# A change to a kernel

A Trainium2 kernel in raw Bass. Each change is traced through the code before it is run; then its result is given, and at the end why.

## The inputs

From the reference program:

~~~python
D_MODEL = 1024
BATCH = 1
SEQ = 256
DEPTH = 1
HG_HEADS = 4
HG_DK = 128
HG_DV = 128
HG_KEY_WIDTH = HG_HEADS * HG_DK
HG_WIDTH = HG_HEADS * HG_DV
HG_CHUNK = 64
MB_HEADS = 8
MB_DH = 64
MB_WIDTH = MB_HEADS * MB_DH
MB_BLOCK = 256
MB_TOPK = 3
MB_QCHUNK = 16
REL_BUCKETS = 32
REL_MAX_DIST = 128
N_GROUPS = 4
EXPERTS_PER_GROUP = 8
N_EXPERTS = N_GROUPS * EXPERTS_PER_GROUP
TOP_K = 2
EXPERT_HIDDEN = 512
MOE_BLOCK = 128
DN_ALPHA = (2.0 * DEPTH) ** 0.25
DN_BETA = (8.0 * DEPTH) ** -0.25
NORM_EPS = 1e-5
IN_SIZES = (HG_KEY_WIDTH, HG_KEY_WIDTH, HG_WIDTH, HG_WIDTH, MB_WIDTH, MB_WIDTH, MB_WIDTH, D_MODEL, D_MODEL)
IN_COLS = sum(IN_SIZES)
DEPTH_2 = 2
FOX_HEADS = 8
FOX_HEAD_DIM = 64
DIFF_HEADS = 4
DIFF_HEAD_DIM = 64
DIFF_V_DIM = 2 * DIFF_HEAD_DIM
FOX_WIDTH = FOX_HEADS * FOX_HEAD_DIM
DIFF_WIDTH = DIFF_HEADS * DIFF_V_DIM
MIX_WIDTH = FOX_WIDTH + DIFF_WIDTH
D_FF = 2816
Q_BLOCK = 128
ROPE_THETA = 10000.0
FFN_RES_WEIGHT = 0.5
IN_COLS_2 = int(sum(IN_SPLITS))
def setup_inputs(seed=0):
    out = dict(first_inputs(seed))
    for name, value in second_inputs(seed + 1).items():
        if name != "x":
            out[name + "_2"] = value
    return out
def setup_inputs(seed=0):
    import zlib
    import numpy as np
    out = dict(_drawn_inputs(seed))
    spreads = {}
    factors = {'lb_logits': 3.875,
     'hg_norm_g': 2.798,
     'rel_bias': 3.114,
     'b_group': 4.058,
     'b_expert': 4.35,
     'ffn1_norm_2': 4.287,
     'lambda_q1_2': 4.528,
     'diff_subln_2': 17.005,
     'ffn2_norm_2': 5.815,
     'final_norm_2': 7.493,
     'mix_norm_2': 2.973,
     'lambda_q2_2': 3.714,
     'lambda_k2_2': 3.305}
    for name, (base, spread) in spreads.items():
        noise = np.random.default_rng([zlib.crc32(name.encode()), seed]).standard_normal(out[name].shape)
        drawn = base * np.exp(spread * noise) if base else spread * noise
        out[name] = __import__('jax').numpy.asarray(drawn.astype(out[name].dtype))
    for name, factor in factors.items():
        out[name] = (out[name] * factor).astype(out[name].dtype)
    return out
~~~

## The kernel

This version passes the check below. Parts that the changes do not touch are left out, as marked.

~~~python
import math
from contextlib import ExitStack
import numpy as np
import concourse.bass as bass
from concourse import mybir
F32 = mybir.dt.float32
F32R = mybir.dt.float32r
I32 = mybir.dt.int32
ALU = mybir.AluOpType
ACT = mybir.ActivationFunctionType
AX = mybir.AxisListType
P = 128
T = 256
TT = T // P
D = 1024
KB = D // P
# ... lines 17 to 20 left out
DH = 64
BUCKETS = 32
# ... lines 23 to 30 left out
D_FF = 2816
CHUNKS = D_FF // P
EPS = 1e-5
# ... lines 34 to 36 left out
SLOT = PER_SLOT * P
# ... lines 38 to 40 left out
PART_A = 16
# ... lines 42 to 44 left out
T_BLOCKS = 36
# ... lines 46 to 50 left out
WIN = 32
# ... lines 52 to 71 left out
LAYER_UNITS = len(MIX_ORDER)
LOCAL = T
SEEN = (slice(0, P), slice(P, 3 * P))
# ... lines 75 to 83 left out
    at, out = 0, {}
# ... lines 85 to 88 left out
PAIRS = KB // 2
# ... lines 90 to 93 left out
def projection_units():
    blocks = [("t", i) for i in range(0, T_BLOCKS, 2)]
# ... lines 96 to 117 left out
class Chain:
# ... lines 119 to 124 left out
    def mark(self, instruction):
        instruction.then_inc(self.sem, 1)
        self.n += 1
    def wait(self):
        self.eng.wait_ge(self.sem, self.n)
# ... lines 130 to 134 left out
def program(nc, x_in, first_w, moe_w, layer_w, consts_in, late_in, iota_in, params_in, rows_in, b_v_in, out):
    ctx = ExitStack()
    with ctx:
        def sb(name, shape, dt=F32):
            return ctx.enter_context(nc.sbuf_tensor(name, shape, dt))
# ... lines 140 to 149 left out
        def S(name):
            if name not in sems:
                sems[name] = ctx.enter_context(nc.semaphore(name))
            return sems[name]
# ... lines 154 to 159 left out
        params = sb("params", [P, p_n])
# ... lines 161 to 163 left out
        x_t = sb("x_t", [P, KB, T])
        h_t = sb("h_t", [P, KB, T])
        sq = sb("sq", [P, KB, T])
        stat = sb("stat", [P, 4, T])
        vtok, hid_vtok = overlaid("vtok", [P, TT, D], 0, {"hid_vtok": (4, 2, T)}, 0)
        probs, hid_probs = overlaid("probs", [P, 4, TT, T], 0, {"hid_probs": (4, 2, T)}, 0)
        probs_t, hid_probs_t = overlaid("probs_t", [P, 2, TT, T], 0, {"hid_probs_t": (2, 2, T)}, 0)
        small = sb("small", [P, 4, 4, TT])
        meta = sb("meta", [1, 2 * EXPERTS], I32)
# ... lines 173 to 181 stand in the diff
        decays = sb("decays", [P, 2, 4 * NSUB])
        r_tok = sb("r_tok", [P, TT])
        mean_tok = sb("mean_tok", [P, 2 * TT + 1])
        negmean, negmean_scaled, eps_col = mean_tok[:, 0:TT], mean_tok[:, TT:2 * TT], mean_tok[:, 2 * TT:]
# ... lines 186 to 208 left out
        mq, mk, grow, bias = one["mq"], one["mk"], one["grow"], one["bias"]
# ... lines 210 to 245 left out
        bank = ctx.enter_context(nc.psum_tensor("bank", [P, 8, 512], F32))
        ps = [bank[:, i, :] for i in range(8)]
# ... lines 248 to 289 left out
        def param(name, i, n=1, parts=P):
            at = p_at[name][0] + i
            return params[0:parts, at:at + n]
# ... lines 293 to 308 left out
        GATE_BANKS = (4, 6, 0, 2)
        FIRST_GATE_BANKS = (2, 0, 4, 6)
        DOWN_BANKS = (0, 2, 4, 6)
        FIRST_DOWN_BANKS = (4, 6, 0, 2)
# ... lines 313 to 354 left out
        def slot_width(q):
            n = q % LAYER_SLOTS
            if is_ffn(q):
                n = n if n < MIX_AT else n - FFN2_AT
# ... lines 359 to 365 stand in the diff
        def hi_of(q):
            return w_hi[:, q % HI_BUFS, :]
        def a_part(q):
            n = q % LAYER_SLOTS
            odd = has_b(q) and (n if n < MIX_AT else n - FFN2_AT) % 2
            return slice(0, KB * P if odd else PART_A * P if has_b(q) else slot_width(q))
# ... lines 372 to 388 left out
        ones, ident = const("ones"), const("ident")
# ... lines 390 to 393 left out
        def _(sp):
            def fill(m):
                half = slice(m % 2 * SLOT, (m % 2 + 1) * SLOT)
                sp.dma_start(moe_slot(m), moe_w[m // 2][:, half]).then_inc(pair_full[m // 2], 16)
            def slot_of(w, at):
                return w[bass.ds(at, 1)].rearrange("a p n -> (a p) n")
            sp.dma_start(x_t[:], x_in).then_inc(S("x_loaded"), 16)
            for n in range(FIRST_SLOTS):
                if n == 0:
# ... lines 403 to 405 left out
                    sp.dma_start(params[:], params_in).then_inc(S("params_loaded"), 16)
# ... lines 407 to 441 left out
            for i in range(2):
                sp.wait_ge(S(EXPERT_SLOT_USED[i]), before)
                half = slice(i * SLOT, (i + 1) * SLOT)
# ... lines 445 to 491 left out
            for p in range(PAIRS):
                pair = slice(2 * p, 2 * p + 2)
                sp.wait_ge(S("h_made"), p + 1)
                sp.dma_start(out[:, pair, :], h_t[:, pair, :]).then_inc(S("stored"), 16)
            sp.wait_ge(S("stored"), 16 * PAIRS)
        @block.gpsimd
        def _(pool):
            own = Chain(pool, S("pool_own"))
            pool.memset(h_t[:], 0.0).then_inc(S("band_p_zero"), 1)
# ... lines 501 to 509 left out
            pool.dma_start(bias, src).then_inc(S("bias_moved"), 16)
# ... lines 511 to 532 left out
            def squares_folded(value):
                for i in range(2):
                    pool.wait_ge(S("sq_ready"), PAIRS * value + 2 * i + 2)
                    a, b = sq[:, 4 * i:4 * i + 2, :], sq[:, 4 * i + 2:4 * i + 4, :]
                    pool.tensor_tensor(a, a, b, ALU.add).then_inc(S("sq_folded"), 1)
            def scaled(layer, f):
                for c in range(CHUNKS):
# ... lines 540 to 542 left out
                    pool.tensor_tensor(up, up, stat[:, 3, :], ALU.mult).then_inc(S("up_scaled"), 1)
            attention()
            pool.wait_ge(S("sq_ready"), 2)
            own(pool.tensor_tensor(sq[:, 0:2, :], sq[:, 0:2, :], sq[:, 2:4, :], ALU.add))
            pool.wait_ge(S("sq_ready"), 3)
            own(pool.tensor_tensor(sq[:, 0:2, :], sq[:, 0:2, :], sq[:, 4:6, :], ALU.add))
            pool.tensor_tensor(sq[:, 0, :], sq[:, 0, :], sq[:, 1, :], ALU.add).then_inc(S("folded"), 1)
            pool.wait_ge(S("wide_done"), PAIRS)
            pool.dma_start(iota, iota_in).then_inc(S("iota_loaded"), 16)
            pool.wait_ge(S("sum_ready"), 2)
# ... lines 553 to 556 left out
            for p in range(PAIRS):
                pair = slice(2 * p, 2 * p + 2)
                by = stat[:, 2:3, :].to_broadcast([P, 2, T])
                own.mark(pool.tensor_tensor(x_t[:, pair, :], x_t[:, pair, :], by, ALU.mult))
            own.wait()
            for p in range(PAIRS):
                pair = slice(2 * p, 2 * p + 2)
                shift = stat[:, 1:2, :].to_broadcast([P, 2, T])
                own.mark(pool.tensor_tensor(x_t[:, pair, :], x_t[:, pair, :], shift, ALU.add))
            own.wait()
            for k in range(KB):
# ... lines 568 to 578 stand in the diff
                    normalised(layer, n)
                squares_folded(3 * layer + 3)
                scaled(layer, 1)
        @block.tensor
        def _(pe):
            def half(bank, i, parts=P):
                return ps[bank][0:parts, i * T:(i + 1) * T]
            def spread_factor(bank, n):
                pe.wait_ge(S("factor_ready"), n + 1)
                for j in range(TT):
                    m = pe.matmul(ps[bank][:, T + j * P:T + (j + 1) * P], r_tok[:, j:j + 1].to_broadcast([P, P]), ident,
                                  start=True, stop=True)
                m.then_inc(S("factor_spread"), 1)
            def second_norm_sums():
                for p in range(PAIRS):
                    pe.wait_ge(S("x_updates"), PAIRS + p + 1)
# ... lines 595 to 621 stand in the diff
            def product(out_ap, a_hi, a_lo, b_hi, b_lo, start, stop, **flags):
                pe.matmul(out_ap, a_hi, b_hi, start=start, stop=False, **flags)
                pe.matmul(out_ap, a_hi, b_lo, start=False, stop=False, **flags)
                return pe.matmul(out_ap, a_lo, b_hi, start=False, stop=stop, **flags)
            def score(n):
# ... lines 627 to 630 left out
                for j in range(TT):
                    for unit in range(2):
                        rows_of = slice(DH * unit, DH * (unit + 1))
                        last = pe.matmul(ps[2 + unit][:, SEEN[j]], mq[rows_of, n, j * P:(j + 1) * P],
                                         mk[rows_of, n, 0:(j + 1) * P], start=True, stop=True)
                last.then_inc(S("score_done"), 1)
            def turn(n):
# ... lines 638 to 640 left out
                for unit in range(2):
                    for i in range(3):
                        last = pe.transpose(ps[6 + unit][:, i * P:(i + 1) * P],
                                            seen[:, 2 * (n % 2) + unit, i * P:(i + 1) * P], ident)
                last.then_inc(S("turned"), 1)
            def values(n):
# ... lines 647 to 652 left out
                for i in range(TT):
                    for unit in range(2):
                        at = 512 + (2 * n + unit) * DH
                        last = pe.matmul(ps[5][DH * unit:DH * (unit + 1), i * P:T], vtok[:, i, at:at + DH],
                                         seen_t[:, unit, i * T:(i + 1) * T - i * P], start=i == 0, stop=i == TT - 1,
                                         skip_group_check=True)
                last.then_inc(S("o_ready"), 1)
            def diagonal(d):
                pe.wait_ge(S("band_p_ready"), d + 1)
                for h in range(HG_HEADS):
                    last = pe.matmul(ps[4][WIN * h:WIN * (h + 1), 0:T], const("one_row")[:, WIN - 1 - d:2 * WIN - 1 - d],
                                     band_p[:, d % 2, h, :], start=d == 0, stop=d == SUB - 1)
                last.then_inc(S("band_done"), 1)
            def turn_band():
                pe.wait_ge(S("band_rows_ready"), 1)
                for j in range(TT):
                    last = pe.transpose(ps[4][:, j * P:(j + 1) * P], band_rows[:, j * P:(j + 1) * P], ident)
                last.then_inc(S("band_turned"), 1)
            def level(m):
# ... lines 672 to 677 left out
                for h in range(HG_HEADS):
                    if m == 3:
                        last = pe.matmul(ps[7][:, h * P:(h + 1) * P], k_hg[:, h, 0:P], q_hg[:, h, P:T],
                                         start=True, stop=True)
                    for j in range(TT if m < 3 else 0):
                        late_t = q_hg[:, h, j * P:(j + 1) * P].rearrange("p (c two l) -> p c two l", two=2, l=n)[:, :, 1, :]
                        at = (2 * h + j) * (P // 2)
                        last = pe.matmul(ps[(2, 3, 6)[m]][:, at:at + P // 2].rearrange("p (c l) -> p c l", l=n),
                                         k_hg[:, h, j * P:(j + 1) * P], late_t, start=True, stop=True)
                last.then_inc(S("level_done"), 1)
            def hg_out():
# ... lines 689 to 691 left out
                for h in range(HG_HEADS):
# ... lines 693 to 695 left out
                    last = pe.matmul(ps[bank][:, h % 2 * T + P:(h % 2 + 1) * T], vtok[:, 1, h * P:(h + 1) * P],
                                     hg_scores[:, h, 2, :], start=False, stop=True, skip_group_check=True)
                last.then_inc(S("hg_o_ready"), 1)
            def hg_sums():
                pe.wait_ge(S("hg_sq_ready"), 1)
                for n in range(HG_HEADS * TT):
                    last = pe.matmul(ps[3][:, n:n + 1], sq[:, n // 2, n % 2 * P:(n % 2 + 1) * P], ones[:, 0:1],
                                     start=True, stop=True)
                last.then_inc(S("hg_sum_ready"), 1)
            def hg_factors():
                pe.wait_ge(S("factor_ready"), 1)
                for n in range(HG_HEADS * TT):
                    last = pe.matmul(ps[6 + n // 4][:, n % 4 * P:(n % 4 + 1) * P],
# ... lines 709 to 863 left out
            def squares_summed(k):
                for j in range(TT):
                    m = pe.matmul(ps[1][:, j:j + 1], sq[:, k, j * P:(j + 1) * P], ones[:, 0:1],
                                  start=k == j == 0, stop=k == KB - 1, skip_group_check=True)
                return m
# ... lines 869 to 1001 left out
                expert(ROUNDS, held, held == LAST_EXPERTS - 1)
            pe.wait_ge(S("moe_done"), 1)
# ... lines 1004 to 1010 stand in the diff
                               start, stop, **flags)
            def block_ready(value, k):
                pe.wait_ge(S("h_ready"), FIRST_H + KB * (value - 1) + k + 1)
            def last_sums(p):
                pe.wait_ge(S("sq_ready"), PAIRS * (1 + 3 * LAYERS) + p + 1)
                for k in (2 * p, 2 * p + 1):
                    if k == KB - 1:
                        pe.wait_ge(S("sq_ready"), PAIRS * (2 + 3 * LAYERS) + 1)
# ... lines 1019 to 1021 left out
                if p == PAIRS - 1:
                    m.then_inc(S("sum_ready"), 1)
            def swiglu(layer, f):
                at = LAYER_SLOTS * layer + FFN2_AT * f
                first_chunk = CHUNKS * (2 * layer + f)
                value = 3 * layer + 1 + 2 * f
                gate_banks, down_banks = (FIRST_GATE_BANKS, FIRST_DOWN_BANKS) if value == 1 else (GATE_BANKS, DOWN_BANKS)
                def gate_up(c):
# ... lines 1030 to 1039 stand in the diff
                    for side, k in sorted(order, key=lambda n: n[1]) if c == 0 else order:
                        q, at_block = gate_up_place(at, c, side, k)
                        if k == 0 and (c % 3 == 1 or side == 0):
                            if c % 3 == 2 or c % 3 == 1 and side == 0:
                                pe.wait_ge(S("lo_b_ready"), b_parts(q))
                            else:
# ... lines 1046 to 1052 stand in the diff
                                  start=k == 0, stop=False, skip_group_check=True)
                        m = pe.matmul(half(first_bank + side, 0), lo_of(q)[:, cols], h_hi[:, k, :],
                                      start=False, stop=k == KB - 1, skip_group_check=True)
                        if c % 3 == 1 and side == 0 and k == KB - 1:
                            m.then_inc(S("b_used"), 1)
                    m.then_inc(S("b_used" if c % 3 == 2 else "a_used"), 1)
                def down(j):
# ... lines 1060 to 1063 left out
                    for c in range(CHUNKS):
# ... lines 1065 to 1067 left out
                        pe.matmul(halves(to), hi_of(q)[:, cols], hid_split(c), start=c == 0, stop=False,
                                  skip_group_check=True)
# ... lines 1070 to 1078 left out
            def mixer(layer):
# ... lines 1080 to 1154 left out
                def values(n):
# ... lines 1156 to 1159 left out
                    for i in range(TT):
                        of = slice(i * T, (i + 1) * T - i * P)
                        if n < 4:
                            m = pe.matmul(ps[6][:, i * P:T], vtok[:, i, 512 + n * P:512 + (n + 1) * P],
                                          pair_t[n % 2][:, 0, of], start=i == 0, stop=i == TT - 1,
                                          skip_group_check=True)
                        else:
                            for unit in range(2):
                                cols = (2 * (n - 4) + unit) * DH
                                m = pe.matmul(ps[6][DH * unit:DH * (unit + 1), i * P:T], vtok[:, i, cols:cols + DH],
                                              pair_t[n % 2][:, unit, of], start=i == 0, stop=i == TT - 1,
                                              skip_group_check=True)
# ... lines 1172 to 1180 left out
                def out_part(k):
                    q, side = at + LAYER_UNITS + k // 2, k % 2
# ... lines 1183 to 1186 left out
                    for j in range(KB):
# ... lines 1188 to 1191 left out
                        m = weight_product(half(MIXED_BANKS[j // 2], j % 2), q, (side * KB + j) * P,
                                           h_hi[:, k, :], h_lo[:, k, :], start=k == 0 and j % 2 == 0, stop=k == KB - 1,
                                           skip_group_check=True)
# ... lines 1195 to 1242 left out
            for layer in range(LAYERS):
                swiglu(layer, 0)
# ... lines 1245 to 1251 stand in the diff
            def root(name, value, out_ap, in_ap, told):
                act.wait_ge(S(name), value)
                act.activation(out_ap, in_ap, ACT.Sqrt).then_inc(S(told), 1)
            def squares(waited, value):
                for p in range(PAIRS):
                    act.wait_ge(S(waited), PAIRS * (value - 1) + p + 1)
                    settled(act)
                    pair = slice(2 * p, 2 * p + 2)
                    act.activation(sq[:, pair, :], x_t[:, pair, :], ACT.Square).then_inc(S("sq_ready"), 1)
# ... lines 1261 to 1291 left out
            for k in range(KB):
                if k == 4:
                    hi_third(0, 0)
                act.copy(wide_hi(k), x_t[:, k, :]).then_inc(S("h_hi_ready"), 1)
# ... lines 1296 to 1298 left out
            act.activation(lbs[:, 4:12], lbs[:, 4:12], ACT.Exp).then_inc(S("lb_exp"), 1)
# ... lines 1300 to 1320 left out
            def evacuate(u):
# ... lines 1322 to 1327 left out
                for side in range(2):
                    b = BLOCK_ORDER[i + side]
                    src, by = ps[bank][:, side * T:(side + 1) * T], param("b_in", b)
# ... lines 1331 to 1337 left out
                    elif b < 16:
                        m = act.activation(mq[:, b - 12, :], src, ACT.Identity, bias=lbs[:, 8 + b:9 + b],
                                           scale=DH ** -0.5)
# ... lines 1341 to 1446 left out
            def expert_pass(nth, passes_end=None):
# ... lines 1448 to 1452 left out
                act.activation(two["sg"], ps[0][:, 0:P], ACT.Silu).then_inc(S("moe_silu"), 1)
# ... lines 1454 to 1473 left out
            act.copy(lbs[:, 0:1], lbs[:, 4:5]).then_inc(S("moe_done"), 1)
# ... lines 1475 to 1486 left out
            def hi_parts(at, c):
                for q, part in parts_of(at, c):
                    if part == "a":
                        hi_a(q)
                    else:
                        hi_b(q)
            def square(p):
                pair = slice(2 * p, 2 * p + 2)
                act.activation(sq[:, pair, :], x_t[:, pair, :], ACT.Square).then_inc(S("sq_ready"), 1)
            def pair_hi(value, p):
                act.wait_ge(S("x_updates"), PAIRS * (1 + value) + p + 1)
# ... lines 1498 to 1501 left out
            def mixed_tokens_hi(value, q_before):
                for p in range(PAIRS):
                    act.wait_ge(S("x_updates"), PAIRS * (1 + value) + p + 1)
# ... lines 1505 to 1507 left out
            def norm_root(value, function):
                root("var_ready", 3 + value, stat[:, 0, :], stat[:, 1, :], "std_ready")
                act.activation(lbs[:, 1:2], lbs[:, 4:5], function)
            def table_for_root():
                act.activation(lbs[:, 2:3], lbs[:, 4:5], ACT.Sqrt)
            def swiglu(layer, f):
                at = LAYER_SLOTS * layer + FFN2_AT * f
                value = 3 * layer + 1 + 2 * f
                def copy_halves(c):
                    n = CHUNKS * (2 * layer + f) + c
                    first_bank = (GATE_BANKS if at else FIRST_GATE_BANKS)[c % 4]
# ... lines 1519 to 1521 left out
                    act.copy(gate_pair[:, n % 2], bank[:, first_bank:first_bank + 2, T:2 * T])\
                        .then_inc(S("halves_copied"), 1)
                if f:
                    mixed_tokens_hi(value, at - 1)
                    table_for_root()
# ... lines 1527 to 1546 stand in the diff
                        hi_a(at + GU_SLOTS + (0, 0, 1, 2)[c + 4 - CHUNKS])
                table_for_root()
                for j in range(KB):
# ... lines 1550 to 1556 left out
                    if j % 2:
# ... lines 1558 to 1560 left out
                        elif p < PAIRS - 1:
                            act.wait_ge(S("x_updates"), PAIRS * (2 + 3 * LAYERS) + p + 1)
                            square(p)
                            for k in (2 * p, 2 * p + 1):
                                m = act.activation(h_t[:, k, :], x_t[:, k, :], ACT.Copy, scale=param("final", k))
                            m.then_inc(S("gain_applied"), 1)
                if value == 3 * LAYERS:
# ... lines 1568 to 1575 stand in the diff
                m.then_inc(S("x_updates"), 1)
            def mixer(layer):
                at = LAYER_SLOTS * layer + MIX_AT
# ... lines 1579 to 1611 left out
                def mixed_hi(lo, hi):
                    act.copy(h_hi[:, lo:hi, :], h_t[:, lo:hi, :]).then_inc(S("mix_hi_ready"), 1)
# ... lines 1614 to 1621 left out
                act.activation(ffs[:, 4, :, :], ffs[:, 2, :, :], ACT.Ln, bias=1.0).then_inc(S("forget_log"), 1)
# ... lines 1623 to 1668 left out
                act.wait_ge(S("pair_out"), PAIRED * layer + 8)
                mixed_hi(7, 8)
                for q in (at + MIX_SLOTS, at + MIX_SLOTS + 1):
# ... lines 1672 to 1681 stand in the diff
                    .then_inc(S("h_hi_ready"), 1)
            for layer in range(LAYERS):
# ... lines 1684 to 1686 left out
            table_for_root()
            root("var_ready", 4 + 3 * LAYERS, r_tok[:], r_tok[:], "std_ready")
        @block.vector
        def _(dve):
            own = Chain(dve, S("dve_own"))
            tt, ts, stt = dve.tensor_tensor, dve.tensor_scalar, dve.scalar_tensor_tensor
            def over(a, n, where=1):
                v = a.unsqueeze(where)
                return v.to_broadcast([*v.shape[:where], n, *v.shape[where + 1:]])
# ... lines 1696 to 1733 left out
            def update(value, p, x_by, by, banks=(4, 5, 6, 7)):
# ... lines 1735 to 1740 left out
                m.then_inc(S("x_updates"), 1)
# ... lines 1742 to 1755 left out
            def ffn_update(value, at, p):
                a_part_used(dve, at + GU_SLOTS + 2 * p + 1)
                first_bank = (DOWN_BANKS if at else FIRST_DOWN_BANKS)[p]
                xb = x_t[:, 2 * p:2 * p + 2, :]
                own(stt(xb, bank[:, first_bank:first_bank + 2, 0:T], 0.5, xb, ALU.mult, ALU.add))
                stt(xb, bank[:, first_bank:first_bank + 2, T:2 * T], 0.5, xb, ALU.mult, ALU.add)\
                    .then_inc(S("x_updates"), 1)
            def last_update(at, k):
                a_part_used(dve, at + GU_SLOTS + k)
                to = DOWN_BANKS[k // 2] + k % 2
                own(stt(x_t[:, k, :], ps[to][:, 0:T], 0.5, x_t[:, k, :], ALU.mult, ALU.add))
                stt(x_t[:, k, :], ps[to][:, T:2 * T], 0.5, x_t[:, k, :], ALU.mult, ALU.add).then_inc(S("x_updates"), 1)
            def rms_factor(value):
                dve.wait_ge(S("sum_ready"), 4 + value)
                ts(stat[:, 1, :], half_of(norm_bank(value)), 1.0 / D, EPS, ALU.mult, ALU.add).then_inc(S("var_ready"), 1)
# ... lines 1771 to 1777 stand in the diff
                dve.wait_ge(S("h_hi_ready"), FIRST_H + KB * (value - 1) + k + 1)
                if value == 1:
                    stt(h_lo[:, k, :], h_t[:, k, :], first_bias[:, k:k + 1], h_hi[:, k, :].bitcast(F32),
                        ALU.add, ALU.subtract).then_inc(S("h_ready"), 1)
                    return
                stt(h_lo[:, k, :], x_t[:, k, :], norm_gain(value, k), h_hi[:, k, :].bitcast(F32),
                    ALU.mult, ALU.subtract).then_inc(S("h_ready"), 1)
            def lo_a(q, cols=None):
                if q >= LAYERS * LAYER_SLOTS:
                    return
                cols = cols or a_part(q)
                dve.wait_ge(S("hi_a_ready"), FIRST_SPLIT + q + 1)
                m = tt(lo_of(q)[:, cols], ring[:, PLACES[q % len(PLACES)], cols], hi_of(q)[:, cols].bitcast(F32),
                       ALU.subtract)
                if cols.stop == a_part(q).stop:
                    m.then_inc(S("lo_a_ready"), 1)
            def lo_b(q):
                if has_b(q) and q < LAYERS * LAYER_SLOTS:
                    cols = b_part(q)
                    dve.wait_ge(S("hi_b_ready"), b_parts(q))
                    tt(lo_of(q)[:, cols], ring[:, PLACES[q % len(PLACES)], cols], hi_of(q)[:, cols].bitcast(F32),
                       ALU.subtract).then_inc(S("lo_b_ready"), 1)
            def lo_parts(at, c):
                for q, part in parts_of(at, c):
                    if part == "a":
                        lo_a(q)
                    else:
                        lo_b(q)
            def factor_of_tokens(bank, sums, n):
                dve.wait_ge(S("sum_ready"), sums)
# ... lines 1808 to 1855 stand in the diff
                    lo_third(0, 0)
                dve.wait_ge(S("h_hi_ready"), k + 1)
                tt(wide_lo(k), x_t[:, k, :], wide_hi(k).bitcast(F32), ALU.subtract).then_inc(S("h_ready"), 1)
# ... lines 1859 to 1861 left out
            l0, l1 = param("lb", 0, 4), param("lb", 4, 4)
            own(tt(lbs[:, 0:4], l0, l1, ALU.max))
            dve.memset(eps_col, EPS)
            tt(lbs[:, 4:8], l0, lbs[:, 0:4], ALU.subtract)
            tt(lbs[:, 8:12], l1, lbs[:, 0:4], ALU.subtract).then_inc(S("lb_shifted"), 1)
# ... lines 1867 to 1876 stand in the diff
            own(tt(lbs[:, 12:16], lbs[:, 4:8], lbs[:, 8:12], ALU.mult))
# ... lines 1878 to 1884 stand in the diff
            dve.tensor_copy(bias_row[:, 0:T], ps[5][0:8, 0:T]).then_inc(S("bias_row_ready"), 1)
            split_lo(3)
            dve.wait_ge(S("proj_read"), 4)
            for h in range(HG_HEADS):
                ts(f_hg[:, h, :], f_hg[:, h, :], lbs[:, 16 + h:17 + h], lbs[:, 12 + h:13 + h], ALU.mult, ALU.add)
                m = ts(k_hg[:, h, :], k_hg[:, h, :], lbs[:, 16 + h:17 + h], None, ALU.mult)
# ... lines 1891 to 1939 left out
            def value_out(i):
# ... lines 1941 to 1946 left out
                tt(vtok[:, :, cols], halves(bank), over(b_v[:, cols], TT, 1), ALU.add).then_inc(S("v_read"), 1)
# ... lines 1948 to 1955 left out
            def hg_variance():
                dve.wait_ge(S("hg_sum_ready"), 1)
                ts(diff_stat, ps[3][:, 0:8], 1.0 / P, EPS, ALU.mult, ALU.add).then_inc(S("var_ready"), 1)
            def hg_reciprocal():
                dve.wait_ge(S("std_ready"), 1)
                dve.reciprocal(diff_stat, diff_stat).then_inc(S("factor_ready"), 1)
# ... lines 1962 to 2138 left out
            def picked_moved(nth):
# ... lines 2140 to 2148 left out
                tt(tokens, tokens, over(biases, WIN, 3), ALU.add).then_inc(S("picked_t_ready"), 1)
# ... lines 2150 to 2161 left out
            dve.tensor_reduce(passes_of, more_of, AX.X, ALU.add).then_inc(S("counts_ready"), 1)
            own.mark(stt(rank_of, ps[3][:, 0:TT * EXPERTS].rearrange("p (j n) -> p j n", j=TT), 1.0, assigned,
                         ALU.add, ALU.mult))
            own.wait()
# ... lines 2166 to 2189 left out
            dve.wait_ge(S("x_by_pool"), 1)
# ... lines 2191 to 2196 left out
                m.then_inc(S("lam_ready"), 1)
                tt(lams[:, 5:6], gain(layer, "subln", 0), lam_init(layer, 1), ALU.mult)
# ... lines 2199 to 2211 stand in the diff
                    dve.wait_ge(S("halves_copied"), n + 1)
                    both, sg, hid = gate_pair[:, n % 2], gate_pair[:, n % 2, 0, :], gate_pair[:, n % 2, 1, :]
                    tt(both, bank[:, first_bank:first_bank + 2, 0:T], both, ALU.add).then_inc(S("halves_summed"), 1)
                    dve.wait_ge(S("halves_summed"), n + 1)
# ... lines 2216 to 2222 stand in the diff
                    dve.wait_ge(S("silu_done"), n + 1)
                    dve.wait_ge(S("up_scaled"), n + 1)
# ... lines 2225 to 2228 left out
                for j in range(KB):
                    p = j // 2
                    if not at and j == 1:
                        dve.wait_ge(S("x_updates"), 3 * PAIRS)
                    if value == 3 * LAYERS and p == PAIRS - 1:
                        last_update(at, j)
                        dve.wait_ge(S("x_updates"), PAIRS * (2 + 3 * LAYERS) + j - KB // 2 + 2)
                        own.mark(ts(h_t[:, j, :], x_t[:, j, :], param("final", j), None, ALU.mult))
                    elif j % 2:
# ... lines 2238 to 2246 stand in the diff
                            if f:
                                lo_b(q)
# ... lines 2249 to 2251 left out
            def mixer(layer):
# ... lines 2253 to 2324 left out
                ts(stat[:, 2, :], stat[:, 3, :], DH ** -0.5, None, ALU.mult).then_inc(S("r_ready"), 1)
# ... lines 2326 to 2426 left out
    half = BUCKETS // 2
# ... lines 2428 to 2477 left out
    at = {}
# ... lines 2479 to 2481 left out
        at[name] = slice(first, first + n)
        first += n
    early, later = ("q", "f", "g"), ("mq", "mk", "ga", "gb")
    blocks = slots(flat(*[sub_blocks(w[:, at[n]]) for n in ("q", "f", "mq", "mk", "g", "ga", "gb")]), T_BLOCKS // 3)
# ... lines 2486 to 2532 left out
    params = np.concatenate([
        b_in, columns(i["lb_logits"][0]), columns(i["lb_logits"][1]), columns(i["hg_norm_g"][0]),
        columns(i["ln1_g"][0]), columns(i["ln1_b"][0]), columns(i["ln2_g"][0]), columns(i["ln2_b"][0]),
        rel, columns(i["final_norm_2"]), *per_layer], axis=1)
# ... lines 2537 to 2555 left out
~~~

## The check

Each version is built for the chip and then run in the instruction-level simulator with its race detector on. The run must end, and the outputs must be finite and agree with the reference within bounds. A version can fail by a data race, a semaphore race, a deadlock, NaN or inf, wrong values, a read of memory that it has not written, or a refusal by the build. The simulator fills memory that was never written with NaN and refuses most reads of bytes that still belong to an earlier tile.

## Change 1, to the kernel above

~~~diff
--- before.py
+++ after.py
@@ -173,9 +173,7 @@
         lbs = sb("lbs", [P, 24])
         negb_tile = sb("negb", [P, 12])
         negb = negb_tile[:, 0:4]
-        norm_cols = sb("norm_cols", [P, 4 * KB + 2])
-        gain_squared, gain_bias, gain_first, bias_squared = (norm_cols[:, KB * i:KB * (i + 1)] for i in range(4))
-        bias_sum, bias_mean = norm_cols[:, 4 * KB:4 * KB + 1], norm_cols[:, 4 * KB + 1:4 * KB + 2]
+        gain_first = sb("gain_first", [P, KB])[:, :]
         lams = sb("lams", [P, 8])
         ffs = sb("ffs", [P, 6, TT, 8])
         band = sb("band", [P, 8, SUB])
@@ -359,7 +357,7 @@
                 return SLOT if n < GU_SLOTS - 1 else PART_A * P if n == GU_SLOTS - 1 else CHUNKS * P
             return KB * (VCOLS + 8) if n == MIX_AT + WITH_FORGET else PART_A * P
         def norm_bank(value):
-            return 4 if value % 3 == 2 else 2
+            return 6 if value == 1 else 4 if value % 3 == 2 else 2
         def lo_of(q):
             place = PLACES[q % len(PLACES)]
             return lo_first[:, place, :] if place < 2 else lo_last[:, place - 5, :]
@@ -568,11 +566,19 @@
                 m = pool.tensor_scalar(x_t[:, k, :], x_t[:, k, :], param("ln1_g", k), param("ln1_b", k),
                                        ALU.mult, ALU.add)
             m.then_inc(S("x_by_pool"), 1)
+            for i in range(2):
+                pool.wait_ge(S("raw_squared"), 2 * i + 2)
+                a, b = h_t[:, 4 * i:4 * i + 2, :], h_t[:, 4 * i + 2:4 * i + 4, :]
+                pool.tensor_tensor(a, a, b, ALU.add).then_inc(S("folded"), 1)
             pool.wait_ge(S("x_updates"), 2 * PAIRS)
             pool.dma_start(three["late"], late_in).then_inc(S("late_loaded"), 16)
+            for p in range(PAIRS):
+                pool.wait_ge(S("scaled"), 2 * p + 2)
+                pair = x_t[:, 2 * p:2 * p + 2, :]
+                by = stat[:, 2:3, :].to_broadcast([P, 2, T])
+                pool.tensor_tensor(pair, pair, by, ALU.mult).then_inc(S("x_by_pool"), 1)
             for layer in range(LAYERS):
-                if layer:
-                    squares_folded(3 * layer + 1)
+                squares_folded(3 * layer + 1)
                 scaled(layer, 0)
                 squares_folded(3 * layer + 2)
                 for n in range(PAIRED):
@@ -595,27 +601,12 @@
                     for k in (2 * p, 2 * p + 1):
                         last = pe.matmul(half(0, 0), ones, x_t[:, k, :], start=k == 0, stop=k == KB - 1)
                 last.then_inc(S("sum_ready"), 1)
-                for p in range(PAIRS):
-                    pe.wait_ge(S("centred"), p + 1)
-                    for k in (2 * p, 2 * p + 1):
-                        pe.matmul(half(5, 0), gain_bias[:, k:k + 1].to_broadcast([P, P]), x_t[:, k, :],
-                                  start=k == 0, stop=k == KB - 1)
-                keep_clock(1)
                 for i in range(2):
                     pe.wait_ge(S("folded"), 2 + i)
-                    for k in (4 + 2 * i, 5 + 2 * i):
-                        for j in range(TT):
-                            last = pe.matmul(ps[1][:, j:j + 1], h_t[:, k, j * P:(j + 1) * P], ones[:, 0:1],
-                                             start=i == j == 0 and k == 4, stop=k == KB - 1, skip_group_check=True)
+                    for k in (4 * i, 4 * i + 1):
+                        last = pe.matmul(half(1, 0), ones, h_t[:, k, :], start=k == 0, stop=k == 5)
                 last.then_inc(S("sum_ready"), 1)
-                def weighted_squares(blocks):
-                    for k in blocks:
-                        pe.matmul(half(4, 0), gain_squared[:, k:k + 1].to_broadcast([P, P]), sq[:, k, :],
-                                  start=k == 0, stop=k == KB - 1)
-                weighted_squares(range(2))
-                spread_factor(1, 2)
-                weighted_squares(range(2, KB))
-                pe.matmul(ps[6][:, 0:1], ones, bias_sum, start=True, stop=True).then_inc(S("sum_ready"), 1)
+                keep_clock(6)
             def keep_clock(n, bank=3):
                 for _ in range(n):
                     pe.matmul(half(bank, 0), ident, consts[:, 0:T], start=True, stop=True)
@@ -1004,7 +995,7 @@
             combine(False, "wide_done")
             second_norm_sums()
             def norm_sum(value):
-                pe.wait_ge(S("sq_summed"), value - 1)
+                pe.wait_ge(S("sq_summed"), value)
                 pe.matmul(half(norm_bank(value), 0), ones, sq[:, 0, :], start=True, stop=True).then_inc(S("sum_ready"), 1)
             def weight_product(out_ap, q, at, b_hi, b_lo, start, stop, **flags):
                 return product(out_ap, hi_of(q)[:, at:at + P], lo_of(q)[:, at:at + P], b_hi, b_lo,
@@ -1030,10 +1021,8 @@
                     first_bank = gate_banks[c % 4]
                     if c >= 4:
                         pe.wait_ge(S("halves_summed"), first_chunk + c - 3)
-                    elif value > 1 and first_bank == norm_bank(value):
+                    elif first_bank == norm_bank(value):
                         pe.wait_ge(S("var_ready"), 3 + value)
-                    elif value == 1 and first_bank == 4:
-                        pe.wait_ge(S("var_ready"), 4)
                     if c == 0 and layer and not f:
                         block_ready(value, 5)
                     order = [(side, k) for side in range(2) for k in range(KB)]
@@ -1046,7 +1035,7 @@
                                 pe.wait_ge(S("lo_a_ready"), FIRST_SPLIT + q + 1)
                         if c == 0 and side == 0:
                             block_ready(value, k)
-                        if value > 1 and c == 1 and side == 1 and k == 0:
+                        if c == (2 if value == 1 else 1) and side == 1 and k == 0:
                             norm_sum(value)
                         cols = slice(at_block, at_block + P)
                         pe.matmul(halves(first_bank + side), hi_of(q)[:, cols], h_split[:, :, k, :],
@@ -1245,7 +1234,7 @@
                 mixer(layer)
                 swiglu(layer, 1)
             last_sums(PAIRS - 1)
-            spread_factor(0, 3)
+            spread_factor(0, 2)
         @block.scalar
         def _(act):
             own = Chain(act, S("act_own"))
@@ -1527,20 +1516,20 @@
                 if not at:
                     hi_b(at)
                     hi_b(at + 1)
+                    for p in range(PAIRS):
+                        second_norm_squares(p)
                 hi_a(at + 2)
-                if at:
-                    norm_root(value, ACT.Silu)
-                else:
-                    act.wait_ge(S("var_ready"), 4)
-                    act.activation(stat[:, 0, :], stat[:, 1, :], ACT.Sqrt, bias=bias_mean, scale=1.0 / D)\
-                        .then_inc(S("std_ready"), 1)
-                    act.activation(lbs[:, 1:2], lbs[:, 4:5], ACT.Silu)
+                if not at:
+                    hi_parts(at, 4)
+                norm_root(value, ACT.Silu)
                 for c in range(CHUNKS):
                     n = CHUNKS * (2 * layer + f) + c
                     copy_halves(c)
                     act.wait_ge(S("gate_scaled"), n + 1)
                     sg = gate_pair[:, n % 2, 0, :]
                     act.activation(sg, sg, ACT.Silu).then_inc(S("silu_done"), 1)
+                    if not at and c == 0:
+                        continue
                     if c + 4 < CHUNKS:
                         hi_parts(at, c + 4)
                     elif c != CHUNKS - 3:
@@ -1568,8 +1557,13 @@
                     for k in (KB - 2, KB - 1):
                         act.wait_ge(S("x_updates"), PAIRS * (2 + 3 * LAYERS) + k - KB // 2 + 2)
                         act.activation(sq[:, k, :], x_t[:, k, :], ACT.Square).then_inc(S("sq_ready"), 1)
+            def second_norm_squares(p):
+                act.wait_ge(S("x_by_pool"), 2 + p)
+                for k in (2 * p, 2 * p + 1):
+                    m = act.activation(sq[:, k, :], x_t[:, k, :], ACT.Square, scale=param("ln2_g", k),
+                                       bias=param("ln2_b", k))
+                m.then_inc(S("sq_ready"), 1)
             def second_norm_made(p):
-                act.wait_ge(S("scaled"), KB + p + 1)
                 for k in (2 * p, 2 * p + 1):
                     m = act.activation(x_t[:, k, :], x_t[:, k, :], ACT.Identity, scale=param("ln2_g", k),
                                        bias=param("ln2_b", k))
@@ -1672,10 +1666,15 @@
                     hi_a(q)
                     hi_b(q)
             hi_a(0)
+            for p in range(PAIRS):
+                pair = slice(2 * p, 2 * p + 2)
+                act.wait_ge(S("x_updates"), PAIRS + p + 1)
+                act.activation(h_t[:, pair, :], x_t[:, pair, :], ACT.Square).then_inc(S("raw_squared"), 1)
+            table_for_root()
             hi_a(1)
-            table_for_root()
-            squares("centred", 1)
-            root("var_ready", 3, r_tok[:], r_tok[:], "std_ready")
+            act.wait_ge(S("var_ready"), 3)
+            act.activation(stat[:, 0, :], stat[:, 1, :], ACT.Sqrt, bias=eps_col, scale=1.0 / D)\
+                .then_inc(S("std_ready"), 1)
             for k in range(KB):
                 act.wait_ge(S("scaled"), k + 1)
                 act.activation(h_hi[:, k, :], h_t[:, k, :], ACT.Identity, bias=first_bias[:, k:k + 1])\
@@ -1771,7 +1770,7 @@
                 dve.wait_ge(S("std_ready"), 3 + value)
                 return dve.reciprocal(stat[:, 3, :], stat[:, 0, :])
             def squares_summed(value):
-                dve.wait_ge(S("sq_folded"), 2 * value - 2)
+                dve.wait_ge(S("sq_folded"), 2 * value)
                 own(tt(sq[:, 0:2, :], sq[:, 0:2, :], sq[:, 4:6, :], ALU.add))
                 tt(sq[:, 0, :], sq[:, 0, :], sq[:, 1, :], ALU.add).then_inc(S("sq_summed"), 1)
             def tokens_lo(value, k):
@@ -1808,48 +1807,38 @@
                 ts(r_tok[:], ps[bank][:, 0:TT], 1.0 / D, EPS, ALU.mult, ALU.add).then_inc(S("var_ready"), 1)
                 dve.wait_ge(S("std_ready"), n + 1)
                 dve.reciprocal(r_tok[:], r_tok[:]).then_inc(S("factor_ready"), 1)
-                dve.wait_ge(S("factor_spread"), min(n, 3) + 1)
+                dve.wait_ge(S("factor_spread"), min(n, 2) + 1)
             def half_of(bank):
                 return ps[bank][:, 0:T]
             def second_norm():
-                dve.wait_ge(S("x_updates"), 2 * PAIRS)
-                lo_a(0, slice(0, D))
+                lo_a(0)
+                dve.wait_ge(S("raw_squared"), PAIRS)
                 dve.wait_ge(S("sum_ready"), 3)
-                for p in range(PAIRS):
+                sums = ps[0][:, 0:T]
+                own(ts(stat[:, 0, :], sums, -1.0 / D, None, ALU.mult))
+                own.mark(tt(stat[:, 1, :], sums, stat[:, 0, :], ALU.mult))
+                def centre(p):
                     pair = x_t[:, 2 * p:2 * p + 2, :]
-                    stt(pair, over(ps[0][:, 0:T], 2), -1.0 / D, pair, ALU.mult, ALU.add).then_inc(S("centred"), 1)
-                for i in range(2):
-                    dve.wait_ge(S("sq_ready"), PAIRS + 2 * i + 2)
-                    a, b = sq[:, 4 * i:4 * i + 2, :], sq[:, 4 * i + 2:4 * i + 4, :]
-                    tt(h_t[:, 4 + 2 * i:6 + 2 * i, :], a, b, ALU.add).then_inc(S("folded"), 1)
-                lo_a(0, slice(D, PART_A * P))
+                    own.mark(stt(pair, over(sums, 2), -1.0 / D, pair, ALU.mult, ALU.add))
+                centre(0)
+                centre(1)
                 dve.wait_ge(S("sum_ready"), 4)
-                ts(r_tok[:], ps[1][:, 0:TT], 1.0 / D, EPS, ALU.mult, ALU.add).then_inc(S("var_ready"), 1)
+                own.wait()
+                tt(stat[:, 1, :], stat[:, 1, :], half_of(1), ALU.add).then_inc(S("var_ready"), 1)
+                centre(2)
+                centre(3)
                 dve.wait_ge(S("std_ready"), 3)
-                dve.reciprocal(r_tok[:], r_tok[:]).then_inc(S("factor_ready"), 1)
-                lo_a(1)
-                dve.wait_ge(S("factor_spread"), 3)
+                own.wait()
+                own(dve.reciprocal(stat[:, 2, :], stat[:, 0, :]))
                 for k in range(KB):
-                    stt(h_t[:, k, :], x_t[:, k, :], gain_first[:, k:k + 1], ps[1][:, T:2 * T], ALU.mult, ALU.mult)\
+                    stt(h_t[:, k, :], x_t[:, k, :], gain_first[:, k:k + 1], stat[:, 2, :], ALU.mult, ALU.mult)\
                         .then_inc(S("scaled"), 1)
                     if k >= 2:
                         tokens_lo(1, k - 2)
-                own.mark(dve.tensor_copy(stat[:, 2, :], ps[1][:, T:2 * T]))
                 tokens_lo(1, KB - 2)
                 tokens_lo(1, KB - 1)
                 lo_b(0)
-            def first_factor():
-                dve.wait_ge(S("sum_ready"), 5)
-                own(ts(bias_mean, ps[6][:, 0:1], 1.0 / D, EPS, ALU.mult, ALU.add))
-                own(tt(stat[:, 1, :], stat[:, 2, :], half_of(4), ALU.mult))
-                own(stt(stat[:, 1, :], half_of(5), 2.0, stat[:, 1, :], ALU.mult, ALU.add))
-                tt(stat[:, 1, :], stat[:, 1, :], stat[:, 2, :], ALU.mult).then_inc(S("var_ready"), 1)
-                lo_b(1)
-                dve.wait_ge(S("std_ready"), 4)
-                own(dve.reciprocal(stat[:, 3, :], stat[:, 0, :]))
-            def residual_scaled(p):
-                pair = x_t[:, 2 * p:2 * p + 2, :]
-                tt(pair, pair, over(stat[:, 2, :], 2), ALU.mult).then_inc(S("scaled"), 1)
+                lo_a(1)
             dve.wait_ge(S("x_loaded"), 16)
             for k in range(KB):
                 if k == 4:
@@ -1867,10 +1856,7 @@
             ts(negb, param("b_in", 4, 4), -1.0, None, ALU.mult)
             at = p_at["layers"][0] + l_at["ffn1"][0]
             tt(negb_tile[:, 4:12], param("ln2_b", 0, KB), params[:, at:at + KB], ALU.mult)
-            tt(gain_squared, param("ln2_g", 0, KB), param("ln2_g", 0, KB), ALU.mult)
-            tt(gain_bias, param("ln2_g", 0, KB), param("ln2_b", 0, KB), ALU.mult)
-            tt(gain_first, param("ln2_g", 0, KB), params[:, at:at + KB], ALU.mult)
-            own.mark(tt(bias_squared, param("ln2_b", 0, KB), param("ln2_b", 0, KB), ALU.mult))
+            own.mark(tt(gain_first, param("ln2_g", 0, KB), params[:, at:at + KB], ALU.mult))
             dve.wait_ge(S("lb_exp"), 1)
             own(tt(lbs[:, 0:4], lbs[:, 4:8], lbs[:, 8:12], ALU.add))
             own(dve.reciprocal(lbs[:, 8:12], lbs[:, 0:4]))
@@ -1878,7 +1864,6 @@
             own(ts(lbs[:, 16:20], lbs[:, 12:16], -1.0, 1.0, ALU.mult, ALU.add))
             ts(lbs[:, 20:24], param("b_in", 12, 4), DH ** -0.5, None, ALU.mult).then_inc(S("lb_ready"), 1)
             own.wait()
-            dve.tensor_reduce(bias_sum, bias_squared, AX.X, ALU.add)
             split_lo(1)
             split_lo(2)
             dve.wait_ge(S("bias_row_done"), 1)
@@ -2199,13 +2184,14 @@
             def swiglu(layer, f):
                 at = LAYER_SLOTS * layer + FFN2_AT * f
                 value = 3 * layer + 1 + 2 * f
-                if at:
-                    squares_summed(value)
-                    if f:
-                        lo_b(at + 1)
-                    own(rms_factor(value))
-                else:
-                    first_factor()
+                if not at:
+                    lo_b(1)
+                squares_summed(value)
+                if f:
+                    lo_b(at + 1)
+                if not at:
+                    lo_parts(at, 3)
+                own(rms_factor(value))
                 for c in range(CHUNKS):
                     n = CHUNKS * (2 * layer + f) + c
                     first_bank = (GATE_BANKS if at else FIRST_GATE_BANKS)[c % 4]
@@ -2216,7 +2202,10 @@
                     tt(sg, sg, stat[:, 3, :], ALU.mult).then_inc(S("gate_scaled"), 1)
                     if f == 0 and c == 4:
                         layer_constants(layer)
-                    if c + 3 < CHUNKS:
+                    if not at and c < 2:
+                        if c == 0:
+                            lo_parts(at, 4)
+                    elif c + 3 < CHUNKS:
                         lo_parts(at, c + 3)
                     elif c != CHUNKS - 2:
                         lo_a(at + GU_SLOTS + (0, 0, 1)[c + 3 - CHUNKS])
@@ -2238,9 +2227,6 @@
                         ffn_update(value + 2, at, p)
                     if j < KB - 2:
                         lo_a(at + GU_SLOTS + 2 + j)
-                    if not at and j == 0:
-                        for pair in range(PAIRS):
-                            residual_scaled(pair)
                     if j == KB - 2:
                         for q in (at + FFN_SLOTS, at + FFN_SLOTS + 1):
                             lo_a(q)
~~~

### Trace

1. The hunks in order.
- `norm_cols` shrinks to `gain_first` [P, 8].
- `norm_bank(1)` becomes 6.
- Pool gains two folds of h_t (`folded`), four in-place scalings of x_t by stat[:,2] (`x_by_pool` 2..5), and `squares_folded(1)`.
- PE's second-norm sums use banks 0 and 1 only, and `spread_factor(1, 2)` goes.
- `norm_sum` waits `sq_summed` at value; gate_up's bank wait and the place of `norm_sum` change; the last spread takes index 2.
- ACT's swiglu gains `second_norm_squares` and an early `hi_parts(at, 4)`, with `continue` at c=0. `second_norm_made` loses its wait. The prologue makes raw squares in h_t and a Sqrt biased by `eps_col`.
- DVE: `squares_summed` count, `min(n, 2)`, a new `second_norm`, swiglu's lo order, constants removed, `residual_scaled` removed.

2. Space and names. The new tile is smaller. `gain_first` is written by `own.mark(tt(gain_first, ...))`, followed by `own(...)` calls that wait, before `second_norm` reads it. No printed line still reads `gain_squared`, `gain_bias`, `bias_sum`, `bias_mean` or `bias_squared`. `eps_col` is set by `dve.memset(eps_col, EPS)`, long before the DVE increment to `var_ready` 3 that ACT waits on. Nested functions are defined before swiglu is called.

3. Can raw squares meet stale or shared x_t? ACT waits `x_updates` 5, 6, 7, 8 and writes h_t pairs 0..3, `raw_squared` 1..4. DVE's first `centre` follows `raw_squared` 4 and `sum_ready` 3, so ACT's and PE's reads of x_t are over. Whether h_t has an earlier reader at `x_updates` 5 depends on left-out combine lines, so nothing is claimed from them.

4. The fold. Pool, i=0: waits `raw_squared` 2. But a is h_t[0:2] and b is h_t[2:4], which are pairs 0 and 1; count 2 covers both. i=1 waits 4 and covers pairs 2 and 3. `folded` had one earlier increment, so these make 2 and 3, and PE waits 2 and 3. PE's k runs 0, 1, 4, 5: `start=k == 0` once, `stop=k == 5` last. The blocks hold all eight squares. The result is in ps[1][:, 0:256], `sum_ready` 4.

5. DVE arithmetic. stat0 = -s/D, waited through `own(...)`. stat1 = s·stat0 = -s²/D, marked. After `sum_ready` 4 and `own.wait()`, `half_of(1)` is added: Σx² - s²/D = D·var. ACT takes sqrt(stat1/D + eps). The value is right. Each instruction has one PSUM input, which the Trainium skill's VectorE limit allows.

6. Does the DVE pipeline leave an unguarded read? `centre(2)` and `centre(3)` are marked, `own.wait()` precedes the reciprocal, and `own(dve.reciprocal(stat[:, 2, :], ...))` is waited before any h_t write. stat0 is overwritten by ACT only after `var_ready` 3, issued after the wait that covered the DVE reader of stat0. The h_t overwrite comes after `sum_ready` 4, which covers PE's reads and, through `folded`, Pool's.

7. PSUM banks. DVE reads bank 0 from `sum_ready` 3 while PE writes bank 1; DVE reads bank 1 while PE runs `keep_clock(6)` on bank 3. Chunk 0 writes banks 2 and 3. Chunk 1 writes 0 and 1: it follows chunk 0's `block_ready(value, k)`, whose `h_ready` comes from tokens_lo, after the waited centring and after stat1's read of bank 1, whose result fed `std_ready` 3. Closed. Chunk 2 writes 4 and 5; at side 1, k=0, `norm_sum(1)` writes bank 6. Chunk 3 has first_bank 6 and equals `norm_bank(1)`, so it waits `var_ready` 4, issued by the DVE read of bank 6.

8. x_t on Pool. For p=0 it waits `scaled` 2: DVE has read blocks 0 and 1. p=1 waits 4 and p=3 waits 8. tokens_lo for value 1 reads h_t and h_hi, never x_t. stat2 was completed before `scaled` 1. ACT's `second_norm_squares(p)` waits `x_by_pool` 2+p; one increment existed before, so 2..5 match p=0..3. `second_norm_made` on the same queue comes later and needs no `scaled` wait, since ACT already saw `x_by_pool` 5.

9. Counts. `sq_ready`: the passing code waited PAIRS + 2i + 2 for the centred squares, so four precede; the new squares give 5..8 and `squares_folded(1)` waits 6 and 8. `sq_folded`: 2 per value, and `squares_summed(1)` waits 2. `sq_summed` 1 is what `norm_sum(1)` waits. `sum_ready`: 3, 4, then 5 from `norm_sum(1)`, matching `4 + value`. `var_ready` and `std_ready`: 3, then 4, matching `3 + value`; the last root's `4 + 3 * LAYERS` is unchanged. `factor_ready` and `factor_spread` lose one each; the last spread now waits `factor_ready` 3, and `min(n, 2) + 1` is 3.

10. Weight order. The printed waits imply chunk 0 = slot 0 a, chunk 1 = slot 0 b and slot 1 a, chunk 2 = slot 1 b, chunk 3 = slot 2 a, chunk 4 = slot 2 b and slot 3 a. ACT makes slots 0, 1, a of 2, then chunk 4's parts, skips c=0, and takes chunk 5 at c=1: nothing missing or doubled. DVE: lo_a(0), lo_b(0), lo_a(1), lo_b(1), chunk 3 before the factor, chunk 4 at c=0, nothing at c=1, chunk 5 at c=2. Also complete and in order.

11. A cycle? DVE's `lo_parts(at, 3)` needs hi_a(2), which ACT issues before `norm_root`. ACT's early `hi_parts(at, 4)` may wait for buffers freed by PE's chunks 0 or 1 (HI_BUFS is left out). Those chunks need only lo_a(0), lo_b(0), lo_a(1) and h_ready, all issued earlier by DVE. PE's chunk 2 needs lo_b(1) and `sq_summed` 1, both ahead of DVE's factor wait. A ring refill for slot 3 needs at most slot 0's or 1's lo parts, also ahead. ACT's second-norm squares need Pool, which needs only `scaled`. No loop appears.

12. Values after the norm. x_t is xhat, sq is (g·xhat + b)², `rms_factor` uses 1/D and EPS, and `second_norm_made` gives g·xhat + b as the residual. h_t uses gain_first and first_bias, the unnormalised product; stat3 scales later. The algebra agrees. E[x²] minus squared mean in fp32 costs little unless the mean dominates.

13. Weighing. Every traced count and overlap closes. The riskiest new access is ACT's early write of h_t at `x_updates` 5, resting on unseen combine lines; its later reuse closes with `dve.wait_ge(S("sum_ready"), 4)`. The next riskiest is Pool's in-place scaling, closed by `pool.wait_ge(S("scaled"), 2 * p + 2)`. The forecast is that it passes.

Verdict before the run: it passes the check (chance of passing: 86 in 100).

### Result

The version passed the check. It also gave the right result on a Trainium2 chip.

## Why change 1 passed

A near version failed with a data race:

~~~text
RaceCondition: Single-core race (core 0)
READ(stat) without proper synchronization with prior op WRITE(stat) which is DVE instruction #529, but this READ is only synchronized with DVE instructions through #528.
Prior Instruction I-12581 : DVE TensorTensor wait:S[dve_own]>=115 out=[dt.float32@stat_set+256:[[1024, 128], [1, 256]]] in=[dt.float32@bank_set:[[4096, 128], [1, 256]], dt.float32@stat_set:[[1024, 128], [1, 256]]] op=AluOpType.mult  update:S[dve_own]++1
[cut]
~~~

From that version to this one:

~~~diff
--- before.py
+++ after.py
@@ -573,5 +573,4 @@
             pool.wait_ge(S("x_updates"), 2 * PAIRS)
             pool.dma_start(three["late"], late_in).then_inc(S("late_loaded"), 16)
-            pool.wait_ge(S("std_ready"), 3)
             for p in range(PAIRS):
                 pool.wait_ge(S("scaled"), 2 * p + 2)
@@ -1825,8 +1824,10 @@
                 centre(1)
                 dve.wait_ge(S("sum_ready"), 4)
+                own.wait()
                 tt(stat[:, 1, :], stat[:, 1, :], half_of(1), ALU.add).then_inc(S("var_ready"), 1)
                 centre(2)
                 centre(3)
                 dve.wait_ge(S("std_ready"), 3)
+                own.wait()
                 own(dve.reciprocal(stat[:, 2, :], stat[:, 0, :]))
                 for k in range(KB):
~~~

The easiest place to break is DVE's read-after-write of `stat[:, 1, :]` in `second_norm`. `own.mark(tt(stat[:, 1, :], sums, stat[:, 0, :], ALU.mult))` increments `dve_own` without waiting, and `tt(stat[:, 1, :], stat[:, 1, :], half_of(1), ALU.add)` later reads that result. `sum_ready` 4 comes from PE's sums of squares and says nothing of this DVE write. The `own.wait()` between them does.

The near version lacked that line. Its message names the multiply of a bank by `stat`, written to `stat_set+256`, as DVE #529, with the read synchronised only through #528. The reader is not printed, but the code leaves only that add: the other reader of this value's slot, ACT's square root, waits on `var_ready`, which the add itself increments, and the reciprocal reads `stat[:, 0, :]`. The message's `dve_own>=115` wait fits the preceding `own(ts(stat[:, 0, :], ...))`.

The rule comes from the message, and a skill page (VectorE) agrees that program order and the DRAIN do not make such a read safe. That page also measured one intervening DVE op as removing the staleness; `centre(0)` and `centre(1)` intervene here, so no run shown says whether the near version would read stale data on a chip.

The second added wait looks redundant, though no run drops it alone: the reciprocal reads `stat[:, 0, :]`, and if `own(...)` marks and then waits, as its uses imply (its body is left out), `own(dve.reciprocal(...))` waits on a count that includes the `centre` marks. The dropped Pool wait is implied by `scaled`, issued after DVE's own `std_ready` wait.

The trace in hindsight. Step 5 decided it: it placed the add "After `sum_ready` 4 and `own.wait()`", the line whose absence failed the near version. It recorded the wait without saying that `sum_ready` alone leaves the read open, and step 13 ranked two other accesses as riskiest. Step 3 and step 13 rested on left-out combine lines for the early h_t write, and step 11 on the unprinted `HI_BUFS` and a guess about ring refill. The pass settles those doubts for this program, and step 12's cancellation doubt for the check's inputs.

To carry over. When a rewrite splits a DVE producer from its DVE reader with `own.mark` and other work, check that a wait on that engine's own count or an explicit drain stands before the read; a wait on another engine's semaphore covers it only if that increment depends on the producer or on a later DVE compute instruction.
